# A change to a kernel

A Trainium2 kernel in Tile. Each change is traced through the code before it is run; then its result is given, and at the end why.

## The inputs

From the reference program:

~~~python
D_MODEL = 1024
BATCH = 1
SEQ = 512
DEPTH = 2
DEC_BATCH = 8
DEC_SEQ = 16
PAST_LEN = 256
CHUNK = 64
N_PREV_CHUNKS = 8
WINDOW = N_PREV_CHUNKS * CHUNK
BAND = (N_PREV_CHUNKS + 1) * CHUNK
N_HEADS = 8
HEAD_DIM = 64
ATTN_W = N_HEADS * HEAD_DIM
CONV_W = 512
CONV_K = 3
REL_CLIP = 128
N_REL = 2 * REL_CLIP + 1
D_FF = 2816
EPS = 1e-6
NEG_INF = -1e30
IN_COLS = 3 * CONV_W + 3 * ATTN_W + 2 * D_MODEL
kernel_name = "hybrid_shortconv_chunkband_macaron_step"
_drawn_inputs = setup_inputs
def setup_inputs(seed: int = 0) -> dict:
    key = jax.random.key(seed)
    ks = jax.random.split(key, 24)
    f32 = jnp.float32
    kv_rows = min(WINDOW, PAST_LEN)
    def nrm(k, shape, scale):
        return jax.random.normal(k, shape, f32) * scale
    def gain(k, shape):
        return 1.0 + 0.02 * jax.random.normal(k, shape, f32)
    return {
        "x_prompt": nrm(ks[0], (BATCH, SEQ, D_MODEL), 1.0),
        "x_sample": nrm(ks[1], (DEC_BATCH, DEC_SEQ, D_MODEL), 1.0),
        "cache_k": nrm(ks[2], (DEPTH, DEC_BATCH, kv_rows, N_HEADS, HEAD_DIM), 1.0),
        "cache_v": nrm(ks[3], (DEPTH, DEC_BATCH, kv_rows, N_HEADS, HEAD_DIM), 1.0),
        "state_conv": nrm(ks[4], (DEPTH, DEC_BATCH, CONV_K - 1, CONV_W), 1.0),
        "norm_ffn1": gain(ks[5], (DEPTH, D_MODEL)),
        "w_ffn1_gu": nrm(ks[6], (DEPTH, D_MODEL, 2 * D_FF), D_MODEL ** -0.5),
        "w_ffn1_down": nrm(ks[7], (DEPTH, D_FF, D_MODEL), D_FF ** -0.5),
        "norm_mix": gain(ks[8], (DEPTH, D_MODEL)),
        "w_in": nrm(ks[9], (DEPTH, D_MODEL, IN_COLS), D_MODEL ** -0.5),
        "b_gate": nrm(ks[10], (DEPTH, 2 * D_MODEL), 0.02),
        "w_conv": nrm(ks[11], (DEPTH, CONV_K, CONV_W), CONV_K ** -0.5),
        "rel_bias": nrm(ks[12], (DEPTH, N_HEADS, N_REL), 0.1),
        "w_conv_out": nrm(ks[13], (DEPTH, CONV_W, D_MODEL), CONV_W ** -0.5),
        "w_attn_out": nrm(ks[14], (DEPTH, ATTN_W, D_MODEL), ATTN_W ** -0.5),
        "w_o": nrm(ks[15], (DEPTH, D_MODEL, D_MODEL), D_MODEL ** -0.5),
        "norm_ffn2": gain(ks[16], (DEPTH, D_MODEL)),
        "w_ffn2_gu": nrm(ks[17], (DEPTH, D_MODEL, 2 * D_FF), D_MODEL ** -0.5),
        "w_ffn2_down": nrm(ks[18], (DEPTH, D_FF, D_MODEL), D_FF ** -0.5),
        "norm_final": gain(ks[19], (D_MODEL,)),
    }
def setup_inputs(seed=0):
    import zlib
    import numpy as np
    out = dict(_drawn_inputs(seed))
    spreads = {}
    factors = {'norm_ffn1': 3.304,
     'b_gate': 29.241,
     'rel_bias': 20.466,
     'norm_ffn2': 5.412,
     'norm_final': 8.049}
    for name, (base, spread) in spreads.items():
        noise = np.random.default_rng([zlib.crc32(name.encode()), seed]).standard_normal(out[name].shape)
        drawn = base * np.exp(spread * noise) if base else spread * noise
        out[name] = __import__('jax').numpy.asarray(drawn.astype(out[name].dtype))
    for name, factor in factors.items():
        out[name] = (out[name] * factor).astype(out[name].dtype)
    return out
~~~

## The kernel

This version passes the check below. Parts that the changes do not touch are left out, as marked.

~~~python
from contextlib import ExitStack
import numpy as np
import concourse.bass as bass
import concourse.tile as tile
from concourse import mybir
from concourse._compat import with_exitstack
from concourse.masks import make_identity
F32 = mybir.dt.float32
F32R = mybir.dt.float32r
AF = mybir.ActivationFunctionType
ALU = mybir.AluOpType
PSUM = bass.MemoryType.PSUM
P = 128
D = 1024
L = 2
SEQ = 512
NB = 8
TS = 16
T = SEQ + NB * TS
HT = T // 2
# ... lines 21 to 23 left out
AW = H * HD
CW = 512
FF = 2816
KT = D // P
FT = FF // P
FH = FT // 2
CT = CW // P
CHUNK = 64
CLIP = 128
CH = 1024
EPS = 1e-6
NEG = -1e30
USEG = 2 + TS
NP = KT // 2
NT = T // P
# ... lines 39 to 45 stand in the diff
O_BG = O_GF + KT
O_WC = O_BG + L * 2 * KT
O_ST = O_WC + L * 3 * CT
NSM = O_ST + L * CT * NB * 2
def chunk_at(name, j):
    at = 0
    for n in FFNS[name][0]:
        if j < at + n:
            return at, n
        at += n
def by_seven(name, j):
    at, n = chunk_at(name, j)
    return n == 4 and at >= FFNS[name][1] and at + n < FT
def ffn_order(name):
    chunks, plain = FFNS[name]
    out, held, j0 = [], [], 0
    for n in chunks:
        ms = list(range(KT)) if held else []
        step = max(2, -(-KT // n))
        for j in range(j0, j0 + n):
            out.append(("std" if j < plain else "gu", j))
            if ms and by_seven(name, held[0]):
                out.append(("rows", (ms[:4], held)))
                ms = ms[4:]
            elif ms:
                out.append(("down", [(m, held) for m in ms[:step]]))
                ms = ms[step:]
        held = list(range(j0, j0 + n))
        j0 += n
    return out + [("cut", None)] + [("down", [(m, held)]) for m in range(KT)]
def mixer_order():
    mix = lambda *rows: ("mix", rows)
    out = [("v", None)] + [mix(("q", p), ("k", p)) for p in range(AW // P)]
    for c in range(0, CT, 2):
        out += [mix(("C", c + i), ("V", c + i)) for i in range(2)] + [mix(("B", c), ("B", c + 1))]
    gates = [mix(("g", m), ("g", m + 1)) for m in range(0, 2 * KT, 2)]
    out += gates[:2] + [("co", m) for m in range(4)]
    for i, g in enumerate(gates[2:]):
# ... lines 84 to 86 left out
def kinds():
    out = []
    def plain(n):
        out.extend([8] * (n // 8) + [n % 8] * (n % 8 > 0))
    def ffn(name):
        held = 0
        for what, a in ffn_order(name):
            if what == "gu":
                plain(held)
                held = 0
                out.append("gu")
            elif what == "std":
                held += 2 * KT
            elif what == "cut":
                plain(held)
                held = 0
            elif what == "rows":
                plain(held)
                held = 0
                out.append("gu")
            else:
                held += sum(len(js) for _, js in a)
        plain(held)
    for l in range(L):
        ffn(f"a{l}")
        held = 0
        for what, _ in mixer_order():
            if what == "mix":
                plain(held)
                held = 0
                out.append("mix")
            else:
                held += {"v": KT * AW // P, "o": KT}.get(what, CT)
        plain(held)
        ffn(f"b{l}")
# ... lines 122 to 124 left out
def halves(t):
    return t.rearrange("p (a b) -> p a b", a=2)
@with_exitstack
def trunk(ctx: ExitStack, tc: tile.TileContext, xin, wst, small, pbias, samplebias, kcache, vcache,
          yout, ko, vo, co):
    nc = tc.nc
    PE, DVE, ACT, POOL, SP = nc.tensor, nc.vector, nc.scalar, nc.gpsimd, nc.sync
    cp = ctx.enter_context(tc.tile_pool(name="cp", bufs=1))
    xp = ctx.enter_context(tc.tile_pool(name="xp", bufs=1))
    hp = ctx.enter_context(tc.tile_pool(name="hp", bufs=KT))
    wp = ctx.enter_context(tc.tile_pool(name="wp", bufs=3))
    tp = ctx.enter_context(tc.tile_pool(name="tp", bufs=4))
    sp = ctx.enter_context(tc.tile_pool(name="sp", bufs=2))
    ps = ExitStack()
    banks = {}
    def layout(name, pairs):
        ps.close()
        banks.clear()
        for tag, n in (("acc", 2 * pairs), ("pr", 4 - 4 * pairs), ("att", 4)):
# ... lines 144 to 146 left out
    ORDERED = {mybir.EngineType.PE, mybir.EngineType.DVE, mybir.EngineType.Activation}
    def acc(name):
        return banks["acc"].tile([P, 2, 512], F32, tag="acc", name=name)
# ... lines 150 to 157 left out
        DVE.tensor_tensor(out=lo, in0=src, in1=hi.bitcast(F32), op=ALU.subtract)
# ... lines 159 to 172 left out
            raw = wp.tile([P, CH], F32, tag="raw", name=f"raw{n}", bufs=3)
# ... lines 174 to 177 left out
        DVE.tensor_tensor(out=out, in0=a, in1=b, op=ALU.add)
# ... lines 179 to 181 left out
    def source(i):
        if i >= len(slabs):
            return None
        if i not in sources:
# ... lines 186 to 191 left out
            else:
# ... lines 193 to 198 left out
                elif arg == 1:
                    flush()
# ... lines 201 to 205 left out
                elif arg == 2:
                    if kind == "gu":
# ... lines 208 to 214 left out
    def prep(i):
# ... lines 216 to 219 left out
        hi = wp.tile([P, CH], F32R, tag="whi", name=f"whi{i}", bufs=3)
        lo = wp.tile([P, CH], F32R, tag="wlo", name=f"wlo{i}", bufs=3)
        ready.append((hi, lo))
        o = 0
        for src, c in parts:
            d = slice(o, o + c.stop - c.start)
            o = d.stop
            ACT.copy(hi[:, d], src[:, c])
            pending.append((lo[:, d], src[:, c], hi[:, d]))
    def flush():
        for lo, src, hi in pending:
            DVE.tensor_tensor(out=lo, in0=src, in1=hi.bitcast(F32), op=ALU.subtract)
        pending.clear()
    used = [0]
    def slab(hold=False):
        flush()
        i = used[0]
        used[0] += 1
        while len(ready) < min(i + 2, len(slabs)):
            prep(len(ready))
            flush()
        prep(i + 2)
        if not hold:
            flush()
        return ready[i], slabs[i]
    def ahead():
        source(len(ready))
    def begin():
        prep(used[0] + 2)
# ... lines 249 to 254 left out
    class Tiles:
        def __init__(self):
            self.cur = None
            self.at = self.n = 0
        def take(self):
            if self.at == self.n:
                self.cur, (kind, _, width) = slab(hold[0])
                assert kind == "plain"
                self.at, self.n = 0, width // P
            j = self.at
            self.at += 1
            return tuple(c[:, j * P : (j + 1) * P] for c in self.cur)
    tiles = Tiles()
    def soon():
        return tc.high_priority(offset=300)
    def steps(ps, ops, at=()):
        n = len(ops)
        for k, (xh, xl) in enumerate(ops):
            if k in at:
                at[k]()
            wh, wl = tiles.take()
            for j, (w, x) in enumerate(((wh, xh), (wh, xl), (wl, xh))):
                for a in range(2):
                    PE.matmul(ps[:, a, :HT], w, x[:, a * HT : (a + 1) * HT],
                              start=k == 0 and j == 0, stop=k == n - 1 and j == 2)
            yield
    def product(ps, ops, at=()):
        for _ in steps(ps, ops, at):
            pass
    def block(ps, s, half, ops, ks, start, stop):
        for kp in ks:
            w = [z[:, (half * NP + kp) * P : (half * NP + kp + 1) * P] for z in s]
            xh, xl = ops(kp)
            for j, (a, b) in enumerate(((w[0], xh), (w[0], xl), (w[1], xh))):
                PE.matmul(ps, a, b, start=start and kp == 0 and j == 0,
                          stop=stop and kp == NP - 1 and j == 2, skip_group_check=True)
    sm = cp.tile([P, NSM], F32, name="sm")
# ... lines 292 to 299 left out
    less = cp.tile([P, L * KT], F32, name="less")
    POOL.tensor_scalar(out=less, in0=sm[:, O_GM : O_GM + L * KT], scalar1=-1.0, scalar2=None, op0=ALU.mult)
# ... lines 302 to 305 left out
            raws.append(wp.tile([P, CH], F32, tag="raw", name="raw0", bufs=3))
# ... lines 307 to 309 left out
    def norm(name, goff, ssum):
        out = []
        for k in range(KT):
# ... lines 313 to 315 left out
            ACT.activation(hi, x[k], AF.Copy, scale=g)
            DVE.scalar_tensor_tensor(out=lo, in0=x[k], scalar=g, in1=hi.bitcast(F32),
                                     op0=ALU.mult, op1=ALU.subtract)
# ... lines 319 to 333 left out
        def spread():
            for a in range(2):
                c = slice(a * HT, (a + 1) * HT)
                ps = pr(f"nbc{name}_{a}")[:, :HT]
                PE.matmul(ps, ones, ssum[:, c], start=True, stop=True)
                ACT.copy(st.rr[:, c], ps)
        return out, st, (sums, spread)
    class Stats:
# ... lines 342 to 345 left out
        def sums(self, parts, ps):
            self.ps = ps
            for c in range(NT):
                for i, z in enumerate(parts):
                    PE.matmul(ps[:, c : c + 1], z[:, c * P : (c + 1) * P], ones[:, 0:1],
                              start=i == 0, stop=i == len(parts) - 1)
        def roots(self):
            ACT.activation(self.s, self.ps[:, :NT], AF.Sqrt, bias=epst[:, 0:1], scale=1.0 / D)
# ... lines 354 to 360 left out
        DVE.tensor_tensor(out=halves(out), in0=two(ps), in1=halves(rr), op=ALU.mult)
    class Expand(Stats):
# ... lines 363 to 370 left out
        def final(self, m, square=True):
# ... lines 372 to 378 left out
            else:
                O = self.fp.tile([P, 5, HT], F32, name=f"xo{n}", tag="odd", bufs=1)
            E = self.E
# ... lines 382 to 386 left out
            B = O[:, 3:5] if odd else E[:, 0:3:2]
# ... lines 388 to 418 left out
        def flush(self):
            for lo, src, hi in self.late:
                DVE.tensor_tensor(out=lo, in0=src, in1=hi.bitcast(F32), op=ALU.subtract)
            self.late.clear()
        def weights(self, m):
# ... lines 424 to 460 left out
    def opening(fp, name, goff, n, put, tails):
        ACT.copy(early, epst)
        ex = Expand(fp, name, goff, None)
        h = []
        whi, wlo = (wp.tile([P, CH], F32R, tag=f"w{t}", name=f"w{t}0", bufs=3) for t in ("hi", "lo"))
# ... lines 466 to 482 left out
        us, gs, ps = [], [], []
# ... lines 484 to 504 left out
        at = {2: {4: begun}, 3: {1: lambda: ex.spread([att(f"nbc{name}_{a}")[:, :HT] for a in range(2)])}}
        for i in range(2 * n):
# ... lines 507 to 510 left out
            if i == 0:
                for k in range(KT):
# ... lines 513 to 516 left out
                    if k == 4:
                        flush()
# ... lines 519 to 525 left out
            flush()
# ... lines 527 to 532 left out
        ahead()
        begin()
        out(2 * n - 1)
        def parts(j, u):
# ... lines 537 to 539 left out
            put(j, (hi, lo))
        for j in sorted(range(n), key=lambda j: j < 2):
            tails.append(lambda j=j: parts(j, us[j]))
        ex.rest = None
        return ex
    def seven(n, bank, X, c1, u2, c5, first, second, third, last):
        def new(i):
            return bank(f"m{i}{n}")[:, :HT]
        def mul(ps, s, half, x, start):
            for ks in (range(NP // 2), range(NP // 2, NP)):
                block(ps, s, half, x, ks, start, True)
                yield
        def weights():
            with tc.high_priority(offset=150):
                return chunk()
        s, pa = weights(), new("a")
        yield from mul(pa, s, 0, X["11"], True)
        with soon():
            ACT.copy(c1, pa)
        pb = new("b")
        yield from mul(pb, s, 1, X["21"], True)
        with soon():
            first(pb)
        s = weights()
        yield from mul(pa, s, 0, X["N6"], False)
        with soon():
            ACT.copy(u2, pa)
        pc = new("c")
        yield from mul(pc, s, 1, X["T5"], True)
        with soon():
            ACT.copy(c5, pc)
        s = weights()
        yield from mul(pa, s, 0, X["T7"], False)
        with soon():
            second(pa)
        yield from mul(pc, s, 1, X["22"], False)
        with soon():
            third(pc)
        s = weights()
        yield from mul(pa, s, 0, X["T4"], False)
        with soon():
            last(pa)
    def gate_up(fp, n, ex, first, turned, tails, put, j, pair, later):
        pa, pb, pc = (att(f"p{i}{n}")[:, :HT] for i in "abc")
        def cap(name):
            return fp.tile([P, 2, HT], F32, tag="cap", name=f"{name}{n}", bufs=5)
        def mul(ps, s, half, x, ks, start, stop):
            block(ps, s, half, lambda kp: tuple(z[:, x] for z in ex.ops[kp]), ks, start, stop)
        def spot(name):
            for p in later:
                p.go(name)
        every, most, end = range(NP), range(NP - 1), range(NP - 1, NP)
        g, u = tmp(f"g{n}"), tmp(f"u{n}")
        t1, t2 = slice(0, HT), slice(HT, T)
        c1, u2 = (z[:, i] for i, z in enumerate([cap("c1_")] * 2))
        c5 = cap("c5_")[:, 0]
        rho = ex.rho
        if first:
            new = not ex.known
            s0, s1 = quiet(), quiet()
            mul(pa, s0, 0, X11, every, True, True)
            ACT.copy(c1, pa)
            if ex.rest:
                ex.rest()
            flush()
# ... lines 605 to 607 left out
            for t in tails[:2]:
                t()
            mul(pc, s1, 1, XT5, every, True, True)
            ACT.copy(c5, pc)
            if new:
                mul(pb, s0, 1, X21, most, True, True)
                mul(pa, s1, 0, XN6, most, False, True)
                mul(pb, s0, 1, X21, end, True, True)
                mul(pa, s1, 0, XN6, end, False, True)
            else:
                mul(pa, s1, 0, XN6, every, False, True)
                mul(pb, s0, 1, X21, every, True, True)
            ACT.copy(u2, pa)
            add(u[:, t1], pb, c1)
            for t in tails[2:]:
                t()
            tails.clear()
            s2 = quiet()
            prep(len(ready))
            flush()
            def third():
                mul(pc, s2, 1, X22, every, False, True)
                add(u[:, t2], pc, u2)
            if new:
                third()
                ex.total(acc(f"nps{n}")[:, 0])
# ... lines 634 to 636 left out
            mul(pa, s2, 0, XT7, every, False, True)
            add(g[:, t2], pa, c5)
            flush()
            if new:
                nbc = acc(f"nbc{n}")
                ex.spread([nbc[:, a, :HT] for a in range(2)])
            DVE.tensor_tensor(out=g[:, t2], in0=g[:, t2], in1=rho[:, t2], op=ALU.mult)
            if not new:
                third()
                prep(len(ready))
                flush()
            s3 = slab(True)[0]
        else:
            s0 = quiet()
            mul(pa, s0, 0, X11, every, True, True)
            ACT.copy(c1, pa)
            prep(used[0] + 1)
            spot("e1a")
            for t in tails:
                t()
            tails.clear()
            spot("e1b")
            flush()
            spot("e1c")
            mul(pb, s0, 1, X21, every, True, True)
            add(u[:, t1], pb, c1)
            s1 = slab(True)[0]
            spot("e2")
            flush()
            mul(pa, s1, 0, XN6, every, False, True)
            ACT.copy(u2, pa)
            spot("e3")
            mul(pc, s1, 1, XT5, every, True, True)
            ACT.copy(c5, pc)
            s2 = slab(True)[0]
            spot("e4")
            mul(pa, s2, 0, XT7, every, False, True)
            add(g[:, t2], pa, c5)
            DVE.tensor_tensor(out=g[:, t2], in0=g[:, t2], in1=rho[:, t2], op=ALU.mult)
            flush()
            spot("e5")
            ahead()
            mul(pc, s2, 1, X22, every, False, True)
            add(u[:, t2], pc, u2)
            s3 = slab(True)[0]
            ahead()
            spot("e6")
        mul(pa, s3, 0, XT4, every, False, True)
        DVE.tensor_tensor(out=g[:, t1], in0=pa, in1=rho[:, t1], op=ALU.mult)
        ACT.activation(g, g, AF.Silu, scale=-1.0)
# ... lines 687 to 694 stand in the diff
            if pair:
                pair.product(n, u, g, hi, lo)
            else:
                DVE.tensor_tensor(out=u, in0=u, in1=g, op=ALU.mult)
# ... lines 699 to 705 stand in the diff
    class Pair:
# ... lines 707 to 715 stand in the diff
                E = self.E = self.fp.tile([P, 3, HT], F32, name=f"de{n}", tag="even", bufs=1)
                DVE.tensor_tensor(out=E[:, 0:3:2], in0=halves(u), in1=halves(g), op=ALU.mult)
                DVE.tensor_tensor(out=E[:, 1], in0=E[:, 0], in1=E[:, 2], op=ALU.subtract)
                flush()
                self.parts(halves(hi), halves(lo), E[:, 0:2])
            else:
                O = self.O = self.fp.tile([P, 5, HT], F32, name=f"do{n}", tag="odd", bufs=1)
                DVE.tensor_tensor(out=O[:, 3:5], in0=halves(u), in1=halves(g), op=ALU.mult)
                flush()
                self.parts(halves(hi), halves(lo), O[:, 3:5])
                self.later.append(self)
# ... lines 727 to 733 stand in the diff
            self.X = {X11: (hi[:, :HT], lo[:, :HT]), XT5: (hi[:, HT:], lo[:, HT:])}
        def odd(self, hi, lo):
            self.X.update({X21: (hi[:, :HT], lo[:, :HT]), X22: (hi[:, HT:], lo[:, HT:])})
        def rest(self):
            E, O = self.E, self.O
            for o, a, b in ((XN6, E[:, 1], O[:, 4]), (XT4, O[:, XN6], O[:, 3])):
                DVE.scalar_tensor_tensor(out=O[:, o], in0=a, scalar=-1.0, in1=b,
                                         op0=ALU.mult, op1=ALU.subtract)
# ... lines 742 to 755 stand in the diff
        C = [att(f"dc{n}_{u}")[:, :HT] for u in range(2)]
        banks2 = lambda z: [z[:, u, :HT] for u in range(2)]
        t1, t2 = slice(0, HT), slice(HT, T)
        def mul(ps, s, half, x, start):
            for u in range(2):
                for i, pair in enumerate(pairs):
                    kp = half * NP + 2 * u + i
                    w = [z[:, kp * P : (kp + 1) * P] for z in s]
                    xh, xl = pair.X[x]
                    for j, (a, b) in enumerate(((w[0], xh), (w[0], xl), (w[1], xh))):
                        PE.matmul(ps[u], a, b, start=start and i == 0 and j == 0,
                                  stop=i == 1 and j == 2, skip_group_check=True)
        def stage(name, src, scale=0.5):
            z = fp.tile([P, 2, HT], F32, tag="cap", name=f"{name}{n}", bufs=5)
            if isinstance(src, list):
                for u in range(2):
                    ACT.activation(z[:, u], src[u], AF.Copy, scale=scale)
            else:
                ACT.activation(z, two(src), AF.Copy, scale=scale)
            return z
        def send(z, r, c):
            for u in range(2):
                POOL.dma_start(x[ms[2 * u + r]][:, c], z[:, u], accum_op=ALU.add)
        def take(src, r, c, scale=0.5):
            for u in range(2):
                xs = x[ms[2 * u + r]][:, c]
                DVE.scalar_tensor_tensor(out=xs, in0=src[u], scalar=scale, in1=xs, op0=ALU.mult, op1=ALU.add)
# ... lines 783 to 824 stand in the diff
        chunks, plain = FFNS[name]
        last = FT - chunks[-1]
        hold[0] = True
        if plain:
            ex = opening(fp, name, goff, plain, act.__setitem__, tails)
        for what, a in ffn_order(name):
            if what in ("std", "cut"):
                continue
            if what == "gu":
                turned = after is not None and not end
                pair = None
                if by_seven(name, a):
                    i, odd = divmod(a - chunk_at(name, a)[0], 2)
                    if not odd:
                        at = chunk_at(name, a)[0]
                        rows = at and by_seven(name, at - 1)
                        pairs[a] = Pair(fp, f"{name}_{a}", i, later, TURNS[0 if rows and not i else 1])
                    pair = pairs[a - odd]
                gate_up(fp, f"{name}_{a}", ex, a == plain, turned, tails, act.__setitem__, a, pair, later)
                continue
            if what == "rows":
                ms, js = a
                down_rows(fp, f"{name}_{js[0]}_{ms[0]}", ms, [pairs[j] for j in js[::2]], tails, later)
                continue
            js = a[0][1]
            if js[0] == last or len(a) * len(js) >= KT:
                for t in tails:
                    t()
                tails.clear()
            if after is not None and js[0] == last:
                nxt = nxt or after()
            if end and js[0] == last:
                nxt.all([act[j] for j in js])
                break
            for m, js in a:
                pd = acc(f"pd{name}_{js[0]}_{m}")
                product(pd, [act[j] for j in js])
                done = nxt and m == KT - 1
                if nxt:
                    nxt.weights(m)
                DVE.scalar_tensor_tensor(out=halves(x[m]), in0=two(pd), scalar=0.5,
                                         in1=halves(x[m]), op0=ALU.mult, op1=ALU.add)
                if not done:
                    flush()
                if nxt:
                    nxt.final(m)
        hold[0] = False
        if not nxt:
            flush()
        return nxt
    def mixer(l, after):
        with tc.tile_pool(name=f"yp{l}", bufs=1, reuse_waits="tile") as yp, \
             tc.tile_pool(name=f"op{l}", bufs=1, reuse_waits="tile") as op:
            yas = yp.tile([P, CT, T], F32, name=f"ya{l}")
            h, st, stats = norm(f"m{l}", O_GM + l * KT, yas[:, 0, :])
            rr = st.rr
            ycp = [yp.tile([P, 2, T], F32, name=f"yc{l}_{c}") for c in range(CT // 2)]
            ycs = [z[:, i] for z in ycp for i in range(2)]
            spool[0] = op
            ops = Operands(l, op, h, ycs, [yas[:, c, :] for c in range(1, CT)])
            t1, t2 = slice(0, HT), slice(HT, T)
            cs = st.caps[:, t1], st.caps[:, t2], op.tile([P, HT], F32, name=f"c5{l}")
            gates = {}
            def sigmoid(g, m, scale=1.0):
                bg = O_BG + l * 2 * KT + m
                ACT.activation(g, g, AF.Sigmoid, bias=sm[:, bg : bg + 1], scale=scale)
            layout(f"a{l}", 0)
            with tc.tile_pool(name=f"mp{l}", bufs=2, reuse_waits="tile") as mp:
                cn = mp.tile([P, CT, 2 * (1 + NB)], F32, name=f"cn{l}", bufs=1)
                rr2 = mp.tile([P, T], F32, name=f"rr2{l}", bufs=1)
                def pair(n, *given):
                    return seven(f"{l}_{n}", pr, ops.X, *cs, *given)
                def upper(u):
                    return lambda pb: add(u[:, t1], pb, cs[0]), lambda pc: add(u[:, t2], pc, cs[1])
                def lower(g, scale=-1.0):
                    def by(c, src):
                        DVE.scalar_tensor_tensor(out=g[:, c], in0=src, scalar=scale, in1=rr[:, c],
                                                 op0=ALU.mult, op1=ALU.mult)
                    def second(pa):
                        add(g[:, t2], pa, cs[2])
                        by(t2, g[:, t2])
                    return second, lambda pa: by(t1, pa)
                def both(n, u, g, third, last, scale=-1.0):
                    (up1, up2), (lo2, lo1) = upper(u), lower(g, scale)
# ... lines 909 to 911 left out
                    def end2(pa):
                        lo1(pa)
                        last()
                    return pair(n, up1, lo2, end1, end2)
# ... lines 916 to 921 left out
                def others():
                    DVE.tensor_tensor(out=rr2, in0=rr, in1=rr, op=ALU.mult)
                    for c in range(0, CT, 2):
                        for i in range(c, c + 2):
                            yield from conv(l, i, pair, upper, cs[2], rr2, cn, ycs[i])
# ... lines 927 to 930 left out
                        def last():
                            DVE.tensor_tensor(out=ycs[c + 1], in0=ycs[c + 1], in1=g, op=ALU.mult)
                        yield from both(f"b{c}", u, g, third, last)
                    POOL.dma_start(co[l], cn)
                    yield from gate_pair(0)
                with tc.manual_schedule(engines={mybir.EngineType.PE}):
                    attention(l, h, st, stats, ops, mp, yas, ycp, both, others())
            layout(f"g{l}", 1)
            with tc.tile_pool(name=f"gp{l}", bufs=1, reuse_waits="tile") as gp, \
                 tc.manual_schedule(engines=ORDERED):
                hold[0] = True
                mo = outputs(l, gp, ops.X, st, cs, ycs, yas, sigmoid, gates)
        ex = after(st)
        with tc.manual_schedule(engines=ORDERED):
# ... lines 945 to 954 left out
    class Operands:
        def __init__(self, l, pool, h, first, second):
            self.l, self.h = l, h
            self.ts = [tuple(pool.tile([P, 3, HT], F32R, name=f"t{i}{l}_{kp}") for i in ("hi", "lo"))
                       for kp in range(NP)]
            self.a = [halves(z) for z in first]
            self.b = [halves(second[kp % len(second)]) for kp in range(NP)]
            t1, t2 = slice(0, HT), slice(HT, T)
# ... lines 963 to 981 left out
        def late(self, kp):
            a, b = self.a[kp], self.b[kp]
            _, go, no = self.gains(kp)
# ... lines 985 to 989 left out
    def outputs(l, gp, X, st, cs, ycs, yas, sigmoid, gates):
        rr, t1, t2 = st.rr, slice(0, HT), slice(HT, T)
        spare = [gp.tile([P, 2, T], F32, name=f"mm{l}_{i}") for i in range(2)]
        mm = ycs + [spare[i // 2][:, i % 2] for i in range(CT)]
        X11, X21, X22, XN6, XT5, XT7, XT4 = (X[i] for i in ("11", "21", "22", "N6", "T5", "T7", "T4"))
        c1, u2, c5 = cs
# ... lines 996 to 1031 left out
            hi, lo = (pool.tile([P, T], F32R, tag=f"{tag}{i}", name=f"{name}{i}") for i in ("hi", "lo"))
# ... lines 1033 to 1047 left out
        def take(y, name, srcs):
            for c, src in enumerate(srcs):
                y.append(parts(gp, f"y{c}", f"{name}{l}_{c}", src))
# ... lines 1051 to 1056 left out
        for m in range(4, 2 * KT, 2):
            gate_pair(m, (lambda: take(ya, "ya", [yas[:, c, :] for c in range(CT)])) if m == KT else None)
            y = yc if m < KT else ya
            last = m == 2 * KT - 2
# ... lines 1061 to 1064 left out
    def attention(l, h, norms, stats, ops, mp, yas, ycp, both, others):
# ... lines 1066 to 1068 left out
        NQ = SEQ // P
# ... lines 1070 to 1072 left out
        ks = mp.tile([P, npair, NB * TS], F32, name=f"ks{l}", bufs=1)
# ... lines 1074 to 1097 left out
        for c in range(KT // 2):
            wh, wl = chunk()
            for kk in range(2):
                if (c, kk) in ((2, 0), (3, 1)):
                    stats[c - 2]()
                xh, xl = h[2 * c + kk]
# ... lines 1104 to 1117 left out
        for i, _ in enumerate(qk(0)):
# ... lines 1119 to 1123 left out
        weights = {}
# ... lines 1125 to 1162 left out
        def values(p):
            pt = [mp.tile([P, offs[-1] + SEQ], F32, name=f"pt{l}_{2 * p + e}", tag="pt") for e in range(2)]
            at = [sum(P * (NQ - i) for i in range(j)) for j in range(NQ)]
# ... lines 1166 to 1204 left out
        held, ptx = {}, [None]
        def sscores(b):
# ... lines 1207 to 1215 left out
            rows = slice(b * TS, (b + 1) * TS)
# ... lines 1217 to 1287 left out
    def conv(l, c, pair, upper, c5, rr2, cn, y):
        n = f"{l}_{c}"
        t1, t2 = slice(0, HT), slice(HT, T)
# ... lines 1291 to 1294 left out
        first, half = upper(ct)
# ... lines 1296 to 1317 left out
    class Final:
# ... lines 1319 to 1322 left out
        def all(self, ops):
            ws = [[tiles.take() for _ in ops] for m in range(KT)]
            flush()
            rr = sp.tile([P, PARTS[0].stop], F32, tag="rr", name="frr", bufs=2)
            A, B = PARTS
# ... lines 1328 to 1331 left out
            for m in range(KT):
                self.product(1, m, ops, ws[m])
                if m == 1:
                    self.ps = att("npsf0")[:, : A.stop // P]
                    for b in range(A.stop // P):
                        for i, z in enumerate(ends):
                            PE.matmul(self.ps[:, b : b + 1], z[:, b * P : (b + 1) * P], ones[:, 0:1],
                                      start=i == 0, stop=i == 1)
                    self.root(0)
                if m == 4:
                    ACT.copy(rr, self.spread(0))
                if m == 5:
                    self.ps = acc("npsf1")[:, :, 0]
# ... lines 1345 to 1347 left out
                self.take(1, m, m < 4)
                if m == 2:
                    self.turn(0)
                for k in {5: (0,), 6: (1, 2)}.get(m, ()):
                    self.out(k, A, rr)
            self.add(self.sq, False, True)
            self.root(1)
            for k in range(3, 6):
                self.out(k, A, rr)
            self.turn(1)
            for k in range(6, KT):
                self.out(k, A, rr)
            ps = self.spread(1)
            for k in range(KT):
                self.out(k, B, ps)
        def product(self, a, m, ops, ws):
            n = PARTS[a].stop - PARTS[a].start
            self.pd = att(f"pdf{a}_{m}")[:, :n]
            for k, ((xh, xl), (wh, wl)) in enumerate(zip(ops, ws)):
                for j, (w, z) in enumerate(((wh, xh), (wh, xl), (wl, xh))):
                    PE.matmul(self.pd, w, z[:, PARTS[a]], start=k == 0 and j == 0,
                              stop=k == len(ops) - 1 and j == 2)
        def take(self, a, m, added):
            xm = x[m][:, PARTS[a]]
            DVE.scalar_tensor_tensor(out=xm, in0=self.pd, scalar=0.5, in1=xm, op0=ALU.mult, op1=ALU.add)
            self.sq = self.ssum[a] if m == 0 else tmp(f"sqf{a}_{m}")[:, : xm.shape[1]]
            ACT.activation(self.sq, xm, AF.Square)
            if m and added:
                add(self.ssum[a], self.ssum[a], self.sq)
        def add(self, z, start=False, stop=False):
            for b in range(2):
                PE.matmul(self.ps[:, b : b + 1], z[:, b * P : (b + 1) * P], ones[:, 0:1],
                          start=start, stop=stop)
        def root(self, a):
            cs = slice(PARTS[a].start // P, PARTS[a].stop // P)
            ACT.activation(self.st.s[:, cs], self.ps, AF.Sqrt,
                           bias=epst[:, 0:1], scale=1.0 / D)
# ... lines 1385 to 1388 left out
        def spread(self, a):
            ps = att(f"nbcf{a}")[:, : PARTS[a].stop - PARTS[a].start]
            PE.matmul(ps, ones, self.ssum[a], start=True, stop=True)
            return ps
        def out(self, k, c, rr):
            DVE.scalar_tensor_tensor(out=x[k][:, c], in0=x[k][:, c], scalar=sm[:, O_GF + k : O_GF + k + 1],
                                     in1=rr, op0=ALU.mult, op1=ALU.mult)
            (ACT if c == PARTS[1] and k % 2 else SP).dma_start(yout[:, k, c], x[k][:, c])
    fp = ExitStack()
    def open_pool(name):
        pool[0] = fp.enter_context(tc.tile_pool(name=name, bufs=1, reuse_waits="tile"))
    layout("f", 1)
    for l in range(L):
        if l == 0:
            open_pool("fp")
            ex = None
        with tc.manual_schedule(engines=ORDERED):
            ffn(f"a{l}", pool[0], ex, O_G1, None)
        fp.close()
        def after(st):
            open_pool(f"fp{l}")
            return Expand(pool[0], f"b{l}", O_G2 + l * KT, st)
        ex = mixer(l, after)
        with tc.manual_schedule(engines=ORDERED):
            if l < L - 1:
                ex = ffn(f"b{l}", pool[0], ex, 0,
                         lambda: Expand(pool[0], f"a{l + 1}", O_G1 + (l + 1) * KT, ex))
            else:
                ffn(f"b{l}", pool[0], ex, 0, Final, True)
    fp.close()
    ps.close()
def _cols(w):
    k, m = w.shape
    return w.reshape(k // P, P, m // P, P).transpose(2, 0, 1, 3)
def _stream(i):
    def chunks(tiles):
        if not tiles:
            return np.zeros((0, P, CH), np.float32)
        t = np.concatenate([z.reshape(-1, P, P) for z in tiles])
        t = np.concatenate([t, np.zeros((-len(t) % 8, P, P), t.dtype)])
        return t.reshape(-1, 8, P, P).transpose(0, 2, 1, 3).reshape(-1, P, CH)
    out = []
    for l in range(L):
        def ffn(name, gu, down):
            g, u = _cols(gu[:, :FF]), _cols(gu[:, FF:])
            d = _cols(down)
            parts, held = [], []
            for what, a in ffn_order(name):
                if what == "gu":
                    if held:
                        parts.append(chunks(held))
                    held = []
                    parts.append(chunks([z[a][o::2] for z in (u, g) for o in range(2)]))
                elif what == "std":
                    held += [g[a], u[a]]
                elif what == "cut":
                    parts.append(chunks(held))
                    held = []
                elif what == "rows":
                    parts.append(chunks(held))
                    held = []
                    ms, js = a
                    parts.append(chunks([d[m][js[0] + o : js[-1] + 1 : 2] for r in range(2)
                                         for o in range(2) for m in ms[r::2]]))
                else:
                    held += [d[m][js[0] : js[-1] + 1] for m, js in a]
            return np.concatenate(parts + [chunks(held)])
        out.append(ffn(f"a{l}", i["w_ffn1_gu"][l], i["w_ffn1_down"][l]))
        w = i["w_in"][l]
        B, C, V, q, k, v, g = np.split(w, np.cumsum([CW, CW, CW, AW, AW, AW]), axis=1)
        q, k = _cols(q), _cols(k)
        rows = {"q": q, "k": k, "B": _cols(B), "C": _cols(C), "V": _cols(V), "g": _cols(g),
                "co": _cols(i["w_conv_out"][l]), "ao": _cols(i["w_attn_out"][l]), "o": _cols(i["w_o"][l])}
        held = []
        for what, m in mixer_order():
            if what == "v":
                out.append(v.reshape(KT // 2, 2, P, AW).transpose(0, 2, 1, 3).reshape(-1, P, CH))
            elif what == "mix":
                out.append(chunks(held))
                held = []
                out.append(chunks([rows[name][a][o::2] for name, a in m for o in range(2)]))
            else:
                held.append(rows[what][m])
        out.append(chunks(held))
        out.append(ffn(f"b{l}", i["w_ffn2_gu"][l], i["w_ffn2_down"][l]))
    return np.concatenate(out)
def _layout(inputs):
# ... lines 1476 to 1480 left out
    st = i["state_conv"].reshape(L, NB, 2, CT, P).transpose(4, 0, 3, 1, 2).reshape(P, -1)
# ... lines 1482 to 1488 left out
    sbias = sbias.reshape(L, P, PAST + TS)
    kc = i["cache_k"].reshape(L, NB, PAST, H // 2, P).transpose(0, 1, 4, 3, 2)
# ... lines 1491 to 1528 left out
~~~

## The check

Each version is built for the chip and then run in the instruction-level simulator with its race detector on. The run must end, and the outputs must be finite and agree with the reference within bounds. A version can fail by a data race, a semaphore race, a deadlock, NaN or inf, wrong values, a read of memory that it has not written, or a refusal by the build. The simulator fills memory that was never written with NaN and refuses most reads of bytes that still belong to an earlier tile. Tile gives a tile its slot at its first write; tiles of one tag take their slots in the order in which the code first writes them, while other ready work may be reordered; a deadlock over slots is found when the kernel is built.

## Change 1, to the kernel above

~~~diff
--- before.py
+++ after.py
@@ -39,7 +39,9 @@
 FFNS = {"a0": ((4, 2, 4, 4, 4, 4), 4), "b0": ((2, 4, 4, 4, 8), 0),
         "a1": ((2, 4, 4, 4, 4, 4), 0), "b1": ((2, 4, 4, 4, 5, 3), 0)}
 PARTS = slice(0, 3 * P), slice(3 * P, T)
-TURNS = (('d1c', 'e1a', 'e1b'), ('e3', 'e4', 'e7'))
+TURNS = (('d3x', 'd5', 'd5', 'e1b', 'e1b'), ('e3', 'e4', 'd1b', 'd1b', 'd1b'))
+TAKE = (7, 3)
+DSPOT = {'begin': 'd1b', 'tail': 'd3', 'flush': 'd1b'}
 XT4, XN6, XT7, X21, X22, X11, XT5 = range(7)
 UW = 2 + SEQ + NB * USEG
 O_G1, O_GM, O_G2, O_GF = 0, L * KT, 2 * L * KT, 3 * L * KT
@@ -687,8 +689,9 @@
         spot("e7")
         flush()
         spot("e8")
-        def tail():
-            begin()
+        def tail(weights=True):
+            if weights:
+                begin()
             DVE.tensor_tensor(out=g, in0=g, in1=rho, op=ALU.mult)
             hi = hp.tile([P, T], F32R, tag="hhi", name=f"ahi{n}")
             lo = hp.tile([P, T], F32R, tag="hlo", name=f"alo{n}")
@@ -699,7 +702,8 @@
                 flush()
                 split(hi, lo, u)
             put(j, (hi, lo))
-            ahead()
+            if weights:
+                ahead()
         tails.append(tail)
         if first and turned:
             tails.append(ex.inverse)
@@ -707,9 +711,11 @@
         def __init__(self, fp, name, i, later, spots):
             self.fp, self.name, self.i, self.later, self.spots = fp, name, i, later, spots
             self.E = None
+        def low(self, lo, hi, z):
+            DVE.tensor_tensor(out=lo, in0=z, in1=hi.bitcast(F32), op=ALU.subtract)
         def parts(self, hi, lo, z):
             ACT.copy(hi, z)
-            DVE.tensor_tensor(out=lo, in0=z, in1=hi.bitcast(F32), op=ALU.subtract)
+            self.low(lo, hi, z)
         def product(self, n, u, g, hi, lo):
             odd = self.E is not None
             if not odd:
@@ -727,7 +733,7 @@
                 self.work, self.step = self.rest(), 0
             (self.odd if odd else self.even)(hi, lo)
         def go(self, spot):
-            while self.step < 3 and self.spots[self.step] == spot:
+            while self.step < 5 and self.spots[self.step] == spot:
                 next(self.work)
                 self.step += 1
         def even(self, hi, lo):
@@ -742,14 +748,17 @@
             DVE.tensor_tensor(out=O[:, XT7], in0=O[:, 4], in1=E[:, 2], op=ALU.subtract)
             yield
             hi, lo = (hp.tile([P, T], F32R, tag=f"h{i}", name=f"t{i}{self.name}") for i in ("hi", "lo"))
-            th, tl = (self.fp.tile([P, HT], F32R, tag=f"t4{i}{self.i}", name=f"t4{i}{self.name}", bufs=1)
+            ACT.copy(halves(hi), O[:, 1:3])
+            yield
+            self.low(halves(lo), halves(hi), O[:, 1:3])
+            self.X.update({XN6: (hi[:, :HT], lo[:, :HT]), XT7: (hi[:, HT:], lo[:, HT:])})
+            yield
+            hi, lo = (self.fp.tile([P, HT], F32R, tag=f"t4{i}{self.i}", name=f"t4{i}{self.name}", bufs=1)
                       for i in ("hi", "lo"))
-            ACT.copy(halves(hi), O[:, 1:3])
-            ACT.copy(th, O[:, 0])
+            ACT.copy(hi, O[:, 0])
             yield
-            for l, h, z in ((halves(lo), halves(hi), O[:, 1:3]), (tl, th, O[:, 0])):
-                DVE.tensor_tensor(out=l, in0=z, in1=h.bitcast(F32), op=ALU.subtract)
-            self.X.update({XN6: (hi[:, :HT], lo[:, :HT]), XT7: (hi[:, HT:], lo[:, HT:]), XT4: (th, tl)})
+            self.low(lo, hi, O[:, 0])
+            self.X[XT4] = hi, lo
             yield
     def down_rows(fp, n, ms, pairs, tails, later):
         A, B = acc(f"da{n}"), acc(f"db{n}")
@@ -783,42 +792,59 @@
         def spot(name):
             for p in later:
                 p.go(name)
+        def evacuate(i, src, r, c, scale=0.5):
+            if i in TAKE:
+                take(banks2(src) if not isinstance(src, list) else src, r, c, scale)
+            else:
+                send(stage(f"c{i}_", src, scale), r, c)
+        def at(name):
+            spot(name)
+            if name == DSPOT["begin"]:
+                begin()
+            if name == DSPOT["tail"]:
+                for t in tails:
+                    t(False)
+                tails.clear()
+            if name == DSPOT["flush"]:
+                flush()
+            spot(name + "x")
         s0 = quiet()
+        at("d0")
         mul(banks2(A), s0, 0, X11, True)
-        spot("d1a")
+        at("d1a")
         send(stage("c1_", A), 0, t1)
         prep(used[0] + 1)
-        spot("d1b")
-        for t in tails:
-            t()
-        tails.clear()
-        flush()
-        spot("d1c")
+        at("d1b")
         mul(banks2(B), s0, 1, X21, True)
-        send(stage("p2_", B), 0, t1)
+        at("d1c")
+        evacuate(2, B, 0, t1)
         s1 = slab(True)[0]
         flush()
-        spot("d2")
+        at("d2")
         mul(banks2(A), s1, 0, XN6, False)
         u2 = stage("u2_", A)
-        spot("d3")
+        at("d3")
         mul(C, s1, 1, XT5, True)
         c5 = stage("c5_", C, -0.5)
         s2 = slab(True)[0]
-        spot("d4")
+        at("d4")
         mul(banks2(A), s2, 0, XT7, False)
-        take(banks2(A), 1, t2, -0.5)
+        evacuate(7, A, 1, t2, -0.5)
         send(c5, 1, t2)
         flush()
+        at("d5")
         ahead()
         mul(C, s2, 1, X22, False)
-        take(C, 0, t2)
+        evacuate(3, C, 0, t2)
         send(u2, 0, t2)
         s3 = slab(True)[0]
+        at("d6")
         ahead()
         mul(banks2(A), s3, 0, XT4, False)
-        send(stage("c4_", A, -0.5), 1, t1)
+        evacuate(4, A, 1, t1, -0.5)
+        at("d7")
         flush()
+        at("d8")
     def ffn(name, fp, ex, goff, after, end=False):
         act, tails, later, pairs = {}, [], [], {}
         nxt = None
~~~

### Trace

1. The diff, hunk by hunk.
 - Constants: `TURNS` rows grow from three spots to five; `TAKE` and `DSPOT` are new.
 - `gate_up`: `tail(weights=True)` makes `begin()` and `ahead()` optional (tags `raw`, `whi`, `wlo`).
 - `Pair`: `low` is factored out of `parts`.
 - `go`: the limit rises from 3 to 5.
 - `rest`: three yields become five. N6/T7 goes to hp tags `hhi`/`hlo`, T4 goes to fp tags `t4hi{i}`/`t4lo{i}`, and the source is `O`, fp tag "odd", bufs=1.
 - `down_rows`: `evacuate` and `at` are added, the tails move to "d3", and `begin` and `flush` stay at "d1b". It touches PSUM banks A, B, C, tag "cap", and `x`.

2. `evacuate`. `TAKE = (7, 3)`. Product 2 gives `send(stage("c2_", B, 0.5), 0, t1)`, as before under another name. Product 7 gives `take(banks2(A), 1, t2, -0.5)`, as before. Product 3 has `C`, already a list, so `take(C, 0, t2, 0.5)`. Product 4 gives `send(stage("c4_", A, -0.5), 1, t1)`. The arithmetic is unchanged. All PSUM reads are on ACT or DVE; the accumulating DMA reads SBUF `z` and is issued from POOL, where the Trainium skill (DMA page) puts accumulation. This closes.

3. `tail(False)` at "d3". Does any product in `down_rows` need the tail's result? In the order from `ffn_order`, a "rows" item follows one gu of the next chunk, so the pending tail belongs to the next chunk (gu 10 for held 6..9). The products read `pair.X` of the held pairs only. `begin()` still runs at "d1b", and the dropped `ahead()` is only a prefetch: `slab` has `while len(ready) < min(i + 2, len(slabs)): prep(...)`. This closes.

4. Five spots against five yields. `rest` now stops after: (0) O[:,1], O[:,0], O[:,2]; (1) `ACT.copy(halves(hi), O[:, 1:3])`; (2) `self.low(halves(lo), halves(hi), O[:, 1:3])` and the X entries N6, T7; (3) `ACT.copy(hi, O[:, 0])`; (4) `self.low(lo, hi, O[:, 0])` and X[XT4]. Five `next` calls meet five yields, so the generator never raises StopIteration. Rebinding `hi, lo` comes after X took the earlier tiles. This closes.

5. Which pair takes which row? `TURNS[0 if rows and not i else 1]`, with `rows = at and by_seven(name, at - 1)`. For a0, chunks (4,2,4,4,4,4) start at 0,4,6,10,14,18; `by_seven` holds for 6, 10, 14 (18+4 is not below 22).
 - Chunk 6, i=0: `by_seven(5)` looks at the chunk of two, so it is False; row 1.
 - Chunk 6, i=1: row 1.
 - Chunk 10, i=0: row 0; i=1: row 1.
 Row 1 is ('e3','e4','d1b','d1b','d1b').

6. Middle trip, chunk 10, pair 0 (row 0). gu 10, rows(0..3 of 6..9), gu 11, rows(4..7), gu 12, gu 13. Tail 10 runs at d3 of the first rows item and allocates E. Tail 11 runs at d3 of the second, allocates O and appends the pair to `later`. `spot(name + "x")` then fires 'd3x' for step 0, 'd5' fires steps 1 and 2, and gu 12's 'e1b' fires steps 3 and 4. The next "odd" tile is tail 13's, in gu 14. All reads of O come before it. This closes.

7. Middle trip, chunk 10, pair 1 (row 1). Tail 13 runs in gu 14 between "e1a" and "e1b" and allocates O; e3 and e4 of gu 14 give steps 0 and 1; rows after gu 14 reach `at("d1b")`, giving steps 2, 3 and 4. N6 is first read after "d2" by `mul(banks2(A), s1, 0, XN6, False)`, so X has it. The next O is tail 15's, at d3 of the second rows item in that chunk. This closes.

8. First trip, chunk 6, pair 0, which has row 1 but no rows item near it. The held chunk here is 4,5 (n == 2), so `ffn_order` gives "down" items: gu 6, down, gu 7, down, gu 8, down, gu 9, down, gu 10, rows. Do the "down" items run tails or spots? The condition is `js[0] == last or len(a) * len(js) >= KT`: `js[0]` is 4 and `last` 18, and 2·2 = 4 against 8, so no, and that branch calls no `go`. Tails thus run in the next `gate_up`.
 - gu 7: tail 6, E0 written.
 - gu 8: tail 7, O0 written through `O[:, 3:5]`, pair 0 appended; e3 gives step 0, e4 gives step 1. The next spot wanted is 'd1b'.
 - Rest of gu 8 and all of gu 9: the `spot` names are e1a to e8 only, so steps 2 to 4 stay pending. Tail 8 writes E1; pair 0 no longer reads E0, so that reuse is fine.
 - gu 10: tail 9 enters the odd branch of pair 1: `O = self.O = self.fp.tile([P, 5, HT], F32, name=f"do{n}", tag="odd", bufs=1)`, then `DVE.tensor_tensor(out=O[:, 3:5], ...)`, the first write of O1.
 - Rows after gu 10: `at("d1b")` calls `p.go` for pair 0, which only now issues `self.low(halves(lo), halves(hi), O[:, 1:3])`, `ACT.copy(hi, O[:, 0])` and `self.low(lo, hi, O[:, 0])`, all reading O0.

9. Can O1 have another slot? The pool is the same `fp`, the tag the same "odd", bufs=1, so there is one slot. O0's slot is released only after all its accessors, among them two DVE instructions and one ACT instruction in the rows item. O1's first write is a DVE instruction earlier in the code. Could the scheduler hoist the late reads above it? `ffn` runs under `tc.manual_schedule(engines=ORDERED)`, and ORDERED includes DVE and Activation, so both keep the code's order. The DVE write of O1 waits for O0's release, and the release waits for DVE reads queued behind that write. That is a cycle.

10. Did the earlier table avoid this? Its row 1 was ('e3', 'e4', 'e7'), all three in gu 8, two gate_up calls ahead of O1. The new spots move the last reads past O1's allocation for this pair only. The same shape occurs in b0, a1 and b1, whose first seven-product chunk starts at 2 behind a chunk of two (`by_seven(1)` is False).

11. Could it show as a wrong read instead? Tile gives O1 the slot at its first write and does not hand out a slot with accessors still to come, so O0's bytes are not overwritten: the instruction cannot be placed. The slot deadlock is found at build time, before any value or race can be examined.

12. Weighing. Steps 2, 3, 4, 6 and 7 close. The one fault is in step 8: for the first seven-product chunk of each ffn, pair 0's last reads of tile "odd" come after pair 1's first write into the only slot. It is certain under any schedule, because DVE order is fixed, and it is met already in a0 at gu 10. The forecast is a deadlock over the slot at the build.

Verdict before the run: it deadlocks (chance of passing: 4 in 100).

### Result

The version deadlocked.

~~~text
DeadlockException: Deadlock detected!
Tile raw31_2020 (needed by I-2021, InstDMACopy from kernel.py::177) is waiting for a slot of tag 'raw' of pool 'wp' (bufs=3); all of that tag's slots are held by raw28_1848, raw29_1866, raw30_1955.
Tile doa0_9_1949 (needed by I-1950, InstTensorTensor from kernel.py::729) is waiting for a slot of tag 'odd' of pool 'fp' (bufs=1); all of that tag's slots are held by doa0_7_1610.
If the tiles on a line above must be live at the same time, raise bufs= for their tag or give some of them another tag.
  line 1536, in kernel: with tile.TileContext(nc) as tc:
~~~

## Trying a fix

Step 8 of the trace found this fault. `doa0_9_1949`, first written by I-1950, wants the single slot of tag 'odd' that `doa0_7_1610` holds for steps 2 to 4 of pair 0, queued behind it on DVE and Activation. The `raw31_2020` line likely follows from the blocked queues.

~~~diff
--- before.py
+++ after.py
@@ -40,5 +40,6 @@
         "a1": ((2, 4, 4, 4, 4, 4), 0), "b1": ((2, 4, 4, 4, 5, 3), 0)}
 PARTS = slice(0, 3 * P), slice(3 * P, T)
-TURNS = (('d3x', 'd5', 'd5', 'e1b', 'e1b'), ('e3', 'e4', 'd1b', 'd1b', 'd1b'))
+TURNS = (('d3x', 'd5', 'd5', 'e1b', 'e1b'), ('e3', 'e4', 'd1b', 'd1b', 'd1b'),
+         ('e3', 'e4', 'e7', 'e7', 'e7'))
 TAKE = (7, 3)
 DSPOT = {'begin': 'd1b', 'tail': 'd3', 'flush': 'd1b'}
@@ -865,5 +866,5 @@
                         at = chunk_at(name, a)[0]
                         rows = at and by_seven(name, at - 1)
-                        pairs[a] = Pair(fp, f"{name}_{a}", i, later, TURNS[0 if rows and not i else 1])
+                        pairs[a] = Pair(fp, f"{name}_{a}", i, later, TURNS[1 if i else 0 if rows else 2])
                     pair = pairs[a - odd]
                 gate_up(fp, f"{name}_{a}", ex, a == plain, turned, tails, act.__setitem__, a, pair, later)
~~~

Pair 0 of each first seven-product chunk now finishes all five steps by "e7" of the `gate_up` whose tail wrote its `O`, before pair 1 writes the next one. The other pairs keep the new spots. No tile is added. At "d5" the turned tile is the ninth of tag `hhi`, but the even tile of the held chunk has had its last read by then. The remaining risk is a weight-slot cycle in left-out lines, hidden by the first stop. Chance of passing: 86 in 100.

The patched version passed the check.

The run confirms that both slot lines go once the first-chunk pair finishes by "e7"; it was not run on a chip. The weight code is unchanged, so `raw31_2020` showed no separate fault. The cause's "queued behind it on DVE and Activation" is imprecise: I-1950 is on DVE, and the later `ACT.copy` stands behind `parts`' own copy. The words "the `gate_up` whose tail wrote its `O`" name the wrong call: tail 7, made by gu 7, runs inside gu 8, and it is gu 8's "e7" by which the a0 pair finishes. The patch cures the fault, giving up only the "d1b" spots for that pair.

## Why change 1 failed

The rule: with `bufs=1` a tag has one slot, given at the next tile's first write, and that write waits for every access of the earlier tile. Reads kept behind it by `ORDERED` can therefore never run. Before the change, the row `('e3', 'e4', 'e7')` issued all reads of this pair's `O` within gu 8, ahead of tail 9.

On a chip. The build stops while the instructions are being ordered, so no program exists and nothing reaches a chip.

The trace in hindsight. The forecast was right. Step 8 decided it: it ran the chunk before any rows item existed. Step 9's count of pending reads, two on DVE and one on ACT, holds on recounting. The first result bears out step 11: the build stops before a wrong read could occur. Step 10's extension to b0, a1 and b1 follows from `FFNS`; the first build stopped in a0, and the patched version gives those pairs the new row too. Step 3 treated the dropped `ahead()` as a prefetch only, and the patched version, which still drops it, passed.

To carry over. When a change moves accesses of a tile to later named points, trace every group of work, the first included, where some of those points may not occur. Check that no access still to come stands, directly or through other waiting instructions, behind the first write of the tile that must take its slot.
